# Start of the modulation phase: splitting the load of the small row vectors, and sending some w_ada pieces through plain fp32 matmuls

A Trainium2 kernel in Tile, reviewed for correctness before it was run.

## The reference

~~~python
import math
import jax, jax.numpy as jnp
from jax import lax
import numpy as np
D_MODEL = 1024
BATCH = 1
SEQ = 1024
DEPTH = 1
GRID_W = 64
CTX_LEN = 256
BLK = 128
WINDOW = 128
ROPE_BASE = 10000.0
EPS = 1e-6
NEG = -1e30
A_HEADS = 8
A_KV = 2
A_DH = 64
B_GROUPS = 4
B_DG = 64
B_CHUNK = 128
C_HEADS = 4
C_DQ = 32
C_DV = 64
D_MIX = A_HEADS * A_DH + B_GROUPS * B_DG + C_HEADS * C_DV
OFF_AQ = 0
OFF_AK = OFF_AQ + A_HEADS * A_DH
OFF_AV = OFF_AK + A_KV * A_DH
OFF_BU = OFF_AV + A_KV * A_DH
OFF_BV = OFF_BU + B_GROUPS * B_DG
OFF_CQ = OFF_BV + B_GROUPS * B_DG
OFF_CK = OFF_CQ + C_HEADS * 2 * C_DQ
OFF_CV = OFF_CK + C_HEADS * 2 * C_DQ
D_IN = OFF_CV + C_HEADS * C_DV
MOE_GROUPS = 4
MOE_PER_GROUP = 4
N_EXPERTS = MOE_GROUPS * MOE_PER_GROUP
MOE_TOPK = 2
D_EXPERT = 512
kernel_name = 'hybrid_parallel_group_dit_block'
def rmsnorm(x, g):
    xf = x.astype(jnp.float32)
    y = xf * lax.rsqrt(jnp.mean(xf * xf, axis=-1, keepdims=True) + EPS)
    return (y * g.astype(jnp.float32)).astype(x.dtype)
def axial_rope(x, rows, cols):
    dh = x.shape[-1]
    n = dh // 4
    inv = ROPE_BASE ** (-jnp.arange(n, dtype=jnp.float32) / n)
    xf = x.astype(jnp.float32)
    def rot(xp, pos):
        ang = pos[:, None] * inv
        cs = jnp.cos(ang)[None, :, None, :]
        sn = jnp.sin(ang)[None, :, None, :]
        x1, x2 = xp[..., :n], xp[..., n:]
        return jnp.concatenate([x1 * cs - x2 * sn, x1 * sn + x2 * cs], axis=-1)
    out = jnp.concatenate([rot(xf[..., :2 * n], rows), rot(xf[..., 2 * n:], cols)], axis=-1)
    return out.astype(x.dtype)
def _sink_probs(scores, sink):
    m = sink
    for s in scores:
        m = jnp.maximum(m, jnp.max(s, axis=-1, keepdims=True))
    es = [jnp.exp(s - m) for s in scores]
    den = jnp.exp(sink - m)
    for e in es:
        den = den + jnp.sum(e, axis=-1, keepdims=True)
    return [e / den for e in es]
def window_sink_attn(q, k, v, kc, vc, sink):
    Bn, S, Hq, dh = q.shape
    Hkv = k.shape[2]
    G = Hq // Hkv
    nb = S // BLK
    scale = dh ** -0.5
    qb = q.reshape(Bn, nb, BLK, Hkv, G, dh)
    def band(t):
        tp = jnp.pad(t, ((0, 0), (BLK, BLK), (0, 0), (0, 0))).reshape(Bn, nb + 2, BLK, Hkv, dh)
        return jnp.concatenate([tp[:, :-2], tp[:, 1:-1], tp[:, 2:]], axis=2)
    kb, vb = band(k), band(v)
    s_loc = jnp.einsum('bnqhgd,bnkhd->bnhgqk', qb, kb).astype(jnp.float32) * scale
    bi = jnp.arange(nb)[:, None, None]
    qpos = bi * BLK + jnp.arange(BLK)[None, :, None]
    kpos = (bi - 1) * BLK + jnp.arange(3 * BLK)[None, None, :]
    mask = (jnp.abs(kpos - qpos) <= WINDOW) & (kpos >= 0) & (kpos < S)
    s_loc = jnp.where(mask[None, :, None, None], s_loc, NEG)
    s_ctx = jnp.einsum('bnqhgd,bchd->bnhgqc', qb, kc).astype(jnp.float32) * scale
    p_loc, p_ctx = _sink_probs([s_loc, s_ctx], sink.astype(jnp.float32).reshape(Hkv, G, 1, 1))
    o = (jnp.einsum('bnhgqk,bnkhd->bnqhgd', p_loc.astype(v.dtype), vb)
         + jnp.einsum('bnhgqc,bchd->bnqhgd', p_ctx.astype(v.dtype), vc))
    return o.reshape(Bn, S, Hq * dh)
def ctx_sink_attn(qc, kc, vc, sink):
    Bn, L, Hq, dh = qc.shape
    Hkv = kc.shape[2]
    G = Hq // Hkv
    qg = qc.reshape(Bn, L, Hkv, G, dh)
    s = jnp.einsum('bqhgd,bkhd->bhgqk', qg, kc).astype(jnp.float32) * dh ** -0.5
    (p,) = _sink_probs([s], sink.astype(jnp.float32).reshape(Hkv, G, 1, 1))
    o = jnp.einsum('bhgqk,bkhd->bqhgd', p.astype(vc.dtype), vc)
    return o.reshape(Bn, L, Hq * dh)
def chunk_gmlp(u, v, ws, bs, gtok):
    Bn, L, _ = u.shape
    nc = L // B_CHUNK
    u = jax.nn.gelu(u).reshape(Bn, nc, B_CHUNK, B_GROUPS, B_DG)
    vf = jax.nn.gelu(v).astype(jnp.float32).reshape(Bn, nc, B_CHUNK, B_GROUPS, B_DG)
    mu = jnp.mean(vf, axis=-1, keepdims=True)
    var = jnp.mean(jnp.square(vf - mu), axis=-1, keepdims=True)
    vn = ((vf - mu) * lax.rsqrt(var + EPS) * gtok.astype(jnp.float32)).astype(u.dtype)
    s = jnp.einsum('gpq,bnqgd->bnpgd', ws, vn) + bs.T[:, :, None]
    return (u * s).reshape(Bn, L, B_GROUPS * B_DG)
def _diff_core(q1, q2, k1, k2, v, lam):
    scale = C_DQ ** -0.5
    p1 = jax.nn.softmax(jnp.einsum('bqhd,bkhd->bhqk', q1, k1).astype(jnp.float32) * scale, axis=-1)
    p2 = jax.nn.softmax(jnp.einsum('bqhd,bkhd->bhqk', q2, k2).astype(jnp.float32) * scale, axis=-1)
    w = p1 - lam * p2
    return jnp.einsum('bhqk,bkhe->bqhe', w.astype(v.dtype), v)
def diff_attn(q1, q2, k1, k2, v, lam):
    Bn, Lq, H, dq = q1.shape
    nb = Lq // BLK
    qb1 = q1.reshape(Bn, nb, BLK, H, dq).swapaxes(0, 1)
    qb2 = q2.reshape(Bn, nb, BLK, H, dq).swapaxes(0, 1)
    out = lax.map(lambda qs: _diff_core(qs[0], qs[1], k1, k2, v, lam), (qb1, qb2))
    return out.swapaxes(0, 1).reshape(Bn, Lq, H, v.shape[-1])
def diff_out(o, gsub, lam_init):
    Bn, L, H, dv = o.shape
    return (rmsnorm(o, gsub) * (1.0 - lam_init)).reshape(Bn, L, H * dv)
def token_mixers(h, hc, w_in, w_out, sink, ws, bs, gtok, gsub, lam, lam_init, rows, cols, ctx_out):
    Bn, S, _ = h.shape
    Lc = hc.shape[1]
    p = h @ w_in
    def heads(lo, hi, n, d):
        return p[..., lo:hi].reshape(Bn, S, n, d)
    def cproj(lo, hi, n, d):
        return (hc @ w_in[:, lo:hi]).reshape(Bn, Lc, n, d)
    qa = axial_rope(heads(OFF_AQ, OFF_AK, A_HEADS, A_DH), rows, cols)
    ka = axial_rope(heads(OFF_AK, OFF_AV, A_KV, A_DH), rows, cols)
    va = heads(OFF_AV, OFF_BU, A_KV, A_DH)
    ka_c = cproj(OFF_AK, OFF_AV, A_KV, A_DH)
    va_c = cproj(OFF_AV, OFF_BU, A_KV, A_DH)
    ya = window_sink_attn(qa, ka, va, ka_c, va_c, sink)
    yb = chunk_gmlp(p[..., OFF_BU:OFF_BV], p[..., OFF_BV:OFF_CQ], ws, bs, gtok)
    qd = axial_rope(heads(OFF_CQ, OFF_CK, 2 * C_HEADS, C_DQ), rows, cols).reshape(Bn, S, C_HEADS, 2, C_DQ)
    kd = axial_rope(heads(OFF_CK, OFF_CV, 2 * C_HEADS, C_DQ), rows, cols).reshape(Bn, S, C_HEADS, 2, C_DQ)
    vd = heads(OFF_CV, D_IN, C_HEADS, C_DV)
    kd_c = cproj(OFF_CK, OFF_CV, 2 * C_HEADS, C_DQ).reshape(Bn, Lc, C_HEADS, 2, C_DQ)
    vd_c = cproj(OFF_CV, D_IN, C_HEADS, C_DV)
    k1 = jnp.concatenate([kd_c[..., 0, :], kd[..., 0, :]], axis=1)
    k2 = jnp.concatenate([kd_c[..., 1, :], kd[..., 1, :]], axis=1)
    vall = jnp.concatenate([vd_c, vd], axis=1)
    yc = diff_out(diff_attn(qd[..., 0, :], qd[..., 1, :], k1, k2, vall, lam), gsub, lam_init)
    y = jnp.concatenate([ya, yb, yc], axis=-1) @ w_out
    if not ctx_out:
        return y, None
    ya_c = ctx_sink_attn(cproj(OFF_AQ, OFF_AK, A_HEADS, A_DH), ka_c, va_c, sink)
    yb_c = chunk_gmlp(hc @ w_in[:, OFF_BU:OFF_BV], hc @ w_in[:, OFF_BV:OFF_CQ], ws, bs, gtok)
    qd_c = cproj(OFF_CQ, OFF_CK, 2 * C_HEADS, C_DQ).reshape(Bn, Lc, C_HEADS, 2, C_DQ)
    yc_c = diff_out(diff_attn(qd_c[..., 0, :], qd_c[..., 1, :], kd_c[..., 0, :], kd_c[..., 1, :], vd_c, lam), gsub, lam_init)
    y_c = jnp.concatenate([ya_c, yb_c, yc_c], axis=-1) @ w_out
    return y, y_c
def hier_moe(h, w_rg, b_rg, w_re, b_re, w_gate, w_up, w_down):
    Bn, L, D = h.shape
    t = h.reshape(-1, D)
    pg = jax.nn.softmax((t @ w_rg).astype(jnp.float32) + b_rg.astype(jnp.float32), axis=-1)
    ptop, gsel = lax.top_k(pg, 1)
    le = ((t @ w_re).astype(jnp.float32) + b_re.astype(jnp.float32)).reshape(-1, MOE_GROUPS, MOE_PER_GROUP)
    le_g = jnp.sum(le * jax.nn.one_hot(gsel[:, 0], MOE_GROUPS, dtype=jnp.float32)[:, :, None], axis=1)
    lv, li = lax.top_k(le_g, MOE_TOPK)
    w = jax.nn.softmax(lv, axis=-1) * ptop
    eid = gsel * MOE_PER_GROUP + li
    gates = jnp.sum(jax.nn.one_hot(eid, N_EXPERTS, dtype=jnp.float32) * w[..., None], axis=1)
    y = jnp.zeros(t.shape, jnp.float32)
    for e in range(N_EXPERTS):
        he = jax.nn.silu(t @ w_gate[e]) * (t @ w_up[e])
        y = y + gates[:, e:e + 1] * (he @ w_down[e]).astype(jnp.float32)
    return y.astype(h.dtype).reshape(Bn, L, D)
def setup_inputs(seed: int = 0) -> dict:
    key = jax.random.key(seed)
    ks = jax.random.split(key, 32)
    def nrm(k, shape, s):
        return jax.random.normal(k, shape, jnp.float32) * s
    D = D_MODEL
    return {
        'x': nrm(ks[0], (BATCH, SEQ, D), 1.0),
        'c': nrm(ks[1], (BATCH, D), 1.0),
        'ctx': nrm(ks[2], (BATCH, CTX_LEN, D), 1.0),
        'c_ctx': nrm(ks[3], (D,), 1.0),
        'w_ada': nrm(ks[4], (DEPTH, D, 6 * D), 0.2 * D ** -0.5),
        'b_ada': nrm(ks[5], (DEPTH, 6 * D), 0.01),
        'g_mix': 1.0 + nrm(ks[6], (DEPTH, D), 0.01),
        'w_in': nrm(ks[7], (DEPTH, D, D_IN), D ** -0.5),
        'sink': nrm(ks[8], (DEPTH, A_HEADS), 0.5),
        'ws_tok': nrm(ks[9], (DEPTH, B_GROUPS, B_CHUNK, B_CHUNK), B_CHUNK ** -0.5),
        'bs_tok': 1.0 + nrm(ks[10], (DEPTH, B_GROUPS, B_CHUNK), 0.02),
        'g_tok': 1.0 + nrm(ks[11], (DEPTH, B_GROUPS, B_DG), 0.01),
        'lam_q1': nrm(ks[12], (DEPTH, C_DQ), 0.1),
        'lam_k1': nrm(ks[13], (DEPTH, C_DQ), 0.1),
        'lam_q2': nrm(ks[14], (DEPTH, C_DQ), 0.1),
        'lam_k2': nrm(ks[15], (DEPTH, C_DQ), 0.1),
        'g_sub': 1.0 + nrm(ks[16], (DEPTH, C_DV), 0.01),
        'w_out': nrm(ks[17], (DEPTH, D_MIX, D), D_MIX ** -0.5),
        'g_ffn': 1.0 + nrm(ks[18], (DEPTH, D), 0.01),
        'w_rg': nrm(ks[19], (DEPTH, D, MOE_GROUPS), D ** -0.5),
        'b_rg': nrm(ks[20], (DEPTH, MOE_GROUPS), 0.01),
        'w_re': nrm(ks[21], (DEPTH, D, N_EXPERTS), D ** -0.5),
        'b_re': nrm(ks[22], (DEPTH, N_EXPERTS), 0.01),
        'w_gate': nrm(ks[23], (DEPTH, N_EXPERTS, D, D_EXPERT), D ** -0.5),
        'w_up': nrm(ks[24], (DEPTH, N_EXPERTS, D, D_EXPERT), D ** -0.5),
        'w_down': nrm(ks[25], (DEPTH, N_EXPERTS, D_EXPERT, D), D_EXPERT ** -0.5),
        'g_final': 1.0 + nrm(ks[26], (D,), 0.01),
    }
def reference(x, c, ctx, c_ctx, w_ada, b_ada, g_mix, w_in, sink, ws_tok, bs_tok, g_tok,
              lam_q1, lam_k1, lam_q2, lam_k2, g_sub, w_out, g_ffn, w_rg, b_rg, w_re, b_re,
              w_gate, w_up, w_down, g_final):
    S = x.shape[1]
    ROWS = S // GRID_W
    rows = jnp.repeat(jnp.arange(ROWS, dtype=jnp.float32), GRID_W)
    cols = jnp.broadcast_to(jnp.arange(GRID_W, dtype=jnp.float32)[None, :], (ROWS, GRID_W)).reshape(-1)
    xc = ctx
    for l in range(DEPTH):
        last = l == DEPTH - 1
        mod = jax.nn.silu(c) @ w_ada[l] + b_ada[l]
        modc = jax.nn.silu(c_ctx) @ w_ada[l] + b_ada[l]
        sh1, sc1, gt1, sh2, sc2, gt2 = jnp.split(mod[:, None, :], 6, axis=-1)
        csh1, csc1, cgt1, csh2, csc2, cgt2 = jnp.split(modc[None, None, :], 6, axis=-1)
        lam_init = 0.8 - 0.6 * math.exp(-0.3 * l)
        lam = (jnp.exp(jnp.sum(lam_q1[l].astype(jnp.float32) * lam_k1[l].astype(jnp.float32)))
               - jnp.exp(jnp.sum(lam_q2[l].astype(jnp.float32) * lam_k2[l].astype(jnp.float32))) + lam_init)
        h = rmsnorm(x, g_mix[l]) * (1.0 + sc1) + sh1
        hc = rmsnorm(xc, g_mix[l]) * (1.0 + csc1) + csh1
        y, y_c = token_mixers(h, hc, w_in[l], w_out[l], sink[l], ws_tok[l], bs_tok[l], g_tok[l],
                              g_sub[l], lam, lam_init, rows, cols, not last)
        x = x + gt1 * y
        h2 = rmsnorm(x, g_ffn[l]) * (1.0 + sc2) + sh2
        x = x + gt2 * hier_moe(h2, w_rg[l], b_rg[l], w_re[l], b_re[l], w_gate[l], w_up[l], w_down[l])
        if not last:
            xc = xc + cgt1 * y_c
            hc2 = rmsnorm(xc, g_ffn[l]) * (1.0 + csc2) + csh2
            xc = xc + cgt2 * hier_moe(hc2, w_rg[l], b_rg[l], w_re[l], b_re[l], w_gate[l], w_up[l], w_down[l])
    return rmsnorm(x, g_final)
_drawn_inputs = setup_inputs
def setup_inputs(seed=0):
    import zlib
    import numpy as np
    out = dict(_drawn_inputs(seed))
    spreads = {}
    factors = {'ctx': 4.906,
     'c_ctx': 5.163,
     'b_ada': 6.364,
     'g_mix': 8.0,
     'sink': 8.0,
     'bs_tok': 8.0,
     'g_tok': 8.0,
     'lam_q1': 64.0,
     'lam_k1': 8.0,
     'lam_q2': 8.0,
     'lam_k2': 8.0,
     'g_sub': 8.0,
     'g_ffn': 8.0,
     'b_rg': 8.0,
     'b_re': 25.726,
     'g_final': 30.957}
    for name, (base, spread) in spreads.items():
        noise = np.random.default_rng([zlib.crc32(name.encode()), seed]).standard_normal(out[name].shape)
        drawn = base * np.exp(spread * noise) if base else spread * noise
        out[name] = __import__('jax').numpy.asarray(drawn.astype(out[name].dtype))
    for name, factor in factors.items():
        out[name] = (out[name] * factor).astype(out[name].dtype)
    return out
~~~

## The kernel before

This version passed the check below.

Parts that the change does not touch are left out, as marked.

~~~python
import math
from contextlib import ExitStack
import numpy as np
import concourse.bass as bass
import concourse.tile as tile
from concourse import mybir
from concourse._compat import with_exitstack
from concourse.masks import make_identity
F32 = mybir.dt.float32
F32R = mybir.dt.float32r
BF = mybir.dt.bfloat16
I32 = mybir.dt.int32
AF = mybir.ActivationFunctionType
OP = mybir.AluOpType
AX = mybir.AxisListType
PSUM = bass.MemoryType.PSUM
D = 1024
SEQ = 1024
CTX = 256
KD = D // 128
NT = SEQ // 128
NC_T = CTX // 128
EPS = 1e-6
KEYS = {}
SLOW, SLOWA = (2, 4, 6, 8, 10, 14, 16, 18, 20, 22, 24, 26, 28, 30), ((0, 4), (1, 1), (1, 2), (1, 3), (1, 4), (2, 2), (2, 3), (3, 1), (3, 3), (5, 0), (5, 1), (5, 2), (5, 3), (6, 0), (6, 2), (6, 3), (7, 1), (7, 3), (9, 1), (9, 2), (9, 3), (10, 0), (10, 2), (10, 3), (11, 2), (11, 4), (12, 2), (13, 2), (13, 3), (14, 1), (14, 2), (14, 4), (15, 0), (15, 4))
SHIFT = dict(weight=0.000291, ae=-858.79, af=-29721.2, ah=-37410, al=610.22, am=482.41, ap=1217.85, aph=-594.85,
             apl=-16920.8, at=2.44, c0=-335.75, cb=569.1, ce=-704.63, cj=-20453.7, cm=-991.15, cp=1.93, cs=-55994.2,
             ct=650.55, cv=-221, d1=-60016.7, d2=393.4, d3=-32485.4, f1=-851.48, f2=-14469.6, hn=1616.94,
             ho=-2941.09, k0e=-14433.7, k0h=-25612, k0l=-13650, k0t=-30113.2, kae=2968.94, kah=2398.94, kal=-17121.3,
# ... lines 30 to 39 left out
XG, AH = (24, 28), 5
FIN, FINF, LATE = 480, 4, 1
NW, NR, NF, NH = 19, 4, 4, 2
POOLED = (5, 15)
STRIDE = 1408
CAPS = [320, 192, 192, 192, 192, 192] + [128] * 7 + [64] * 3
AGAIN, LAGR = (0, 3, 4), 8.8
FIRST = 2
POOLED0, SLOWH = (6, 9, 10, 11, 13, 15, 18, 19), (3,)
CUT, EARLY, EARLY_SIZES = 6, 192, [128, 64]
ORDER = [0, 9, 13, 8, 3, 10, 4, 5, 1, 6, 14, 2, 7, 15, 12, 11]
DBG = []
STOP = None
class Plan:
    LAT = 0.04
    RESULT = dict(PE=0.17, ACT=0.11, DVE=0.08, POOL=0.04, SP=0.0)
    WINDOW, LITTLE, MUCH = 3.4133, 0.5, 0.92
    def __init__(self, rings):
        self.rings, self.steps, self.W, self.R, self.slot, self.taken, self.dma = rings, [], {}, {}, {}, {}, []
        self.port = []
    def add(self, engine, us, key, run, r=(), w=(), after=(), dma=None, port=False):
        i = len(self.steps)
        self.dma.append(dma if dma is None or isinstance(dma, tuple) else (dma, 1.2, 0.8))
# ... lines 63 to 69 left out
    def order(self):
        n, weight = len(self.steps), self.shift["weight"]
        rank = [weight * (s[2][0] + self.shift.get(s[2][1], 0.0)) for s in self.steps]
        deps, allocs, succ = [set() for _ in range(n)], [None] * n, [[] for _ in range(n)]
        for i, (_, _, _, _, r, w, after) in enumerate(self.steps):
            for v in r:
                deps[i].update(x for x in self.W.get(v, ()) if x != i)
# ... lines 77 to 91 left out
        def room(i):
            best, engine = None, self.steps[i][0]
            for s, v in enumerate(held[allocs[i][0]]):
                users = self.R.get(v, []) + self.W.get(v, [])
                if all(begin[x] is not None for x in users):
# ... lines 97 to 100 left out
        def roll():
            share = clock["busy"] / self.WINDOW
            if clock["full"] and share < self.LITTLE:
                clock["full"] = False
            elif not clock["full"] and share > self.MUCH:
                clock["full"] = True
# ... lines 107 to 121 left out
        while ready:
            best = None
            for i in ready:
# ... lines 125 to 128 left out
                if best is not None and t + rank[i] > best[0]:
                    continue
                s = None
                if allocs[i]:
                    rm = room(i)
                    if rm is None:
                        continue
                    t, s = max(t, rm[0]), rm[1]
                c = (t + rank[i], i, t, s)
# ... lines 138 to 171 left out
def block_kernel(ctx: ExitStack, tc: tile.TileContext, A, out):
    nc = tc.nc
    def dump(name, ap):
        if name in DBG:
            d = nc.dram_tensor("dbg_" + name, list(ap.shape), F32, kind="ExternalOutput").ap()
            nc.sync.dma_start(d, ap)
    consts = ctx.enter_context(tc.tile_pool(name="consts", bufs=1))
    dram = ctx.enter_context(tc.tile_pool(name="dram", bufs=1, space=bass.MemoryType.DRAM))
    ident = consts.tile([128, 128], F32)
    make_identity(nc, ident)
    table = dram.tile([16 * STRIDE, 2], F32)
    h2d = dram.tile([SEQ, D], F32)
    accd = dram.tile([SEQ, D], F32)
    mrow = dram.tile([4, D], F32)
    bud = dram.tile([128, NT, 256], F32)
    extrad = dram.tile([32, 2], I32)
    rc = ctx.enter_context(tc.tile_pool(name="rc", bufs=1))
    tokid = rc.tile([128, NT], I32)
    nc.gpsimd.iota(tokid, pattern=[[128, NT]], base=0, channel_multiplier=1)
    estep = rc.tile([128, 16], F32)
    nc.gpsimd.iota(estep, pattern=[[STRIDE, 16]], base=0, channel_multiplier=0, allow_small_or_imprecise_dtypes=True)
    w4 = rc.tile([128, 4], F32)
    nc.gpsimd.iota(w4, pattern=[[-1, 4]], base=4, channel_multiplier=0, allow_small_or_imprecise_dtypes=True)
    selsum = rc.tile([128, 16], F32)
    nc.vector.memset(selsum, 0.0)
    pA = ExitStack()
    projA = pA.enter_context(tc.tile_pool(name="projA", bufs=1))
    kv = projA.tile([128, 2560], F32, tag="kv", name="kv")
    ka = kv[:, 0:1280].rearrange("p (c n) -> p c n", c=10)
    va = kv[:, 1280:2560].rearrange("p (c n) -> p c n", c=10)
    bu = projA.tile([128, NT, 256], F32, tag="bu", name="bu")
    yc = projA.tile([128, NT, 256], F32, tag="yc", name="yc")
    shared = projA.tile([128, 4096], F32, tag="shared", name="hctx")
    pC = ExitStack()
    projC = pC.enter_context(tc.tile_pool(name="projC", bufs=1))
    kc = projC.tile([128, 4, 10, 64], F32)
    vc = [projC.tile([128, n, 256], F32, tag=t, name=t) for n, t in ((8, "vc"), (2, "vcB"))]
    qc = projC.tile([128, 4, NT, 64], F32, tag="qc", name="qc")
    bv = yc
    with ExitStack() as p1:
        hpool = p1.enter_context(tc.tile_pool(name="hpool", bufs=1))
        hH = hpool.tile([128, KD, SEQ], F32R)
        hL = hpool.tile([128, KD, SEQ], F32R)
        hc = shared.rearrange("p (a k t) -> p a k t", a=2, k=KD).bitcast(F32R)
        wraw = p1.enter_context(tc.tile_pool(name="wraw", bufs=6))
        wspl = p1.enter_context(tc.tile_pool(name="wspl", bufs=9))
        rope = p1.enter_context(tc.tile_pool(name="rope", bufs=1))
        work = p1.enter_context(tc.tile_pool(name="work1", bufs=2))
        psA = p1.enter_context(tc.tile_pool(name="psA", bufs=3, space=PSUM))
        def split_piece(w, slow=False):
            h = wspl.tile([128, 512], F32R, name="wh")
            l = wspl.tile([128, 512], F32R, name="wl")
# ... lines 224 to 229 left out
        early = (early * 2)[:32]
        def load_piece(c0, k, src="w_in"):
            w = early.pop(0) if early else wraw.tile([128, 512], F32, name="wr")
            nc.sync.dma_start(w, A[src][0, k * 128:(k + 1) * 128, c0:c0 + 512])
            return w
        def load_group(c0):
            return [split_piece(load_piece(c0, k)) for k in range(KD)]
        with ExitStack() as p0:
            stage = p0.enter_context(tc.tile_pool(name="stage", bufs=2))
            psT = p0.enter_context(tc.tile_pool(name="psT", bufs=2, space=PSUM))
            psM = p0.enter_context(tc.tile_pool(name="psM", bufs=2, space=PSUM))
            ahead = [load_piece(0, k, "w_ada") for k in range(AH)]
            rows = stage.tile([48, 128], F32, bufs=1)
            nc.sync.dma_start(rows[0:8], A["c"].rearrange("a (k p) -> (a k) p", p=128))
            nc.sync.dma_start(rows[8:16], A["c_ctx"].rearrange("(k p) -> k p", p=128))
            nc.sync.dma_start(rows[16:32], A["b_ada"][0:1, 0:2048].rearrange("a (k p) -> (a k) p", p=128))
            nc.sync.dma_start(rows[32:40], A["g_mix"].rearrange("a (k p) -> (a k) p", p=128))
            nc.sync.dma_start(rows[40:44], A["bs_tok"][0])
            nc.sync.dma_start(rows[44:48], A["bs_tok"][0])
            pr = psT.tile([128, 512], F32, name="pT")
            nc.tensor.transpose(pr[:, :48], rows, ident[:48, :48])
            cols = consts.tile([128, 48], F32)
            nc.vector.tensor_copy(cols, pr[:, :48])
            cs = consts.tile([128, 16], F32)
            nc.scalar.activation(cs, cols[:, 0:16], AF.Silu)
            cs2 = cs.rearrange("p (j k) -> p k j", j=2)
            csx = stage.tile([128, KD, 4], F32R, bufs=1)
            nc.vector.tensor_copy(csx[:, :, 0:2], cs2)
            nc.vector.tensor_sub(csx[:, :, 2:4], cs2, f32(csx[:, :, 0:2]))
            def load_x(tt):
                x = stage.tile([128, D], F32, name="x")
                src = A["ctx"][0, tt * 128:(tt + 1) * 128] if tt < 2 else A["x"][0, (tt - 2) * 128:(tt - 1) * 128]
                nc.sync.dma_start(x, src)
                junk = stage.tile([128, D], BF, name="junk", bufs=1)
                st = stage.tile([128, 4], F32, name="st", bufs=3)
                nc.scalar.activation(junk, x, AF.Square, accum_out=st[:, 0:1])
                nc.vector.tensor_scalar(st[:, 1:2], st[:, 0:1], 1.0 / D, EPS, op0=OP.mult, op1=OP.add)
                nc.scalar.activation(st[:, 2:3], st[:, 1:2], AF.Sqrt)
                nc.vector.reciprocal(st[:, 3:4], st[:, 2:3])
                nc.vector.tensor_scalar(x, x, st[:, 3:4], None, op0=OP.mult)
                return x
            pc = psA.tile([128, 512], F32, name="acc")
            mcol = consts.tile([128, 2, 16], F32)
            acol = consts.tile([128, 2, KD], F32)
            xs = {}
            def take_x(i):
                if i in XG:
                    xs[len(xs)] = load_x(len(xs))
            for g in range(4):
                pm = psM.tile([4, 512], F32, name="pm")
                for k in range(KD):
                    take_x(g * KD + k)
                    h, l = split_piece(ahead.pop(0) if ahead else load_piece(g * 512, k, "w_ada"))
                    turns = [(pm, csx[:, k, :], h), (pm[0:2], csx[:, k, 0:2], l)]
                    for i, (o, c, x) in enumerate(turns if k < KD - 1 else turns[::-1]):
                        nc.tensor.matmul(o, lhsT=c, rhs=x, start=(k + i == 0), stop=(k + i == KD))
                if g == 3:
                    raw_c = []
                    for k in range(KD):
                        take_x(4 * KD + k)
                        raw_c.append((load_piece(1536, k), k % 2 == 1))
                mr = stage.tile([4, 512], F32, name="mr", tag="hf", bufs=1)
                nc.vector.tensor_copy(mr, pm)
                for n in range(4):
                    nc.tensor.transpose(pc[:, g * 16 + n * 4:g * 16 + n * 4 + 4], mr[:, n * 128:(n + 1) * 128], ident[:4, :4])
                chunk = slice(g * 4, g * 4 + 4)
                parts = pc[:, g * 16:g * 16 + 16].rearrange("p (n i j) -> p i j n", i=2, j=2)
                nc.vector.tensor_tensor(mcol[:, :, chunk], parts[:, 0],
                                        cols[:, None, 16 + g * 4:20 + g * 4].to_broadcast([128, 2, 4]), op=OP.add)
                nc.vector.tensor_add(mcol[:, :, chunk], mcol[:, :, chunk], parts[:, 1])
                if g > 1:
                    kk = slice(g * 4 - 8, g * 4 - 4)
                    nc.vector.scalar_tensor_tensor(acol[:, :, kk], mcol[:, :, chunk], 1.0,
                                                   cols[:, None, 24 + g * 4:28 + g * 4].to_broadcast([128, 2, 4]),
                                                   op0=OP.add, op1=OP.mult)
            tab = rope.tile([128, NT, 192], F32)
            nc.vector.tensor_copy(tab[:, 0, 0:1], acol[:, 0, 0:1])
            nc.sync.dma_start(tab, A["rope"])
            for tt in range(10):
                x = xs[tt] if tt in xs else load_x(tt)
                j = 1 if tt < 2 else 0
                for half in range(2):
                    pt = psT.tile([128, 512], F32, name="pT")
                    for i in range(4):
                        k = half * 4 + i
                        nc.tensor.transpose(pt[:, i * 128:(i + 1) * 128], x[:, k * 128:(k + 1) * 128], ident)
                    hf = stage.tile([128, 4, 128], F32, name="hf", tag="hf", bufs=1)
                    for i in range(4):
# ... lines 318 to 320 left out
                    if tt + half == 0:
                        group_c = [split_piece(*w) for w in raw_c]
                    if tt < 2:
                        dh = hc[:, 0, half * 4:half * 4 + 4, tt * 128:(tt + 1) * 128]
# ... lines 325 to 331 left out
        def rotate(dst, p, t, dh, off):
# ... lines 333 to 336 left out
            t2 = work.tile([128, 512], F32, name="rt")[:, :heads * dh]
# ... lines 338 to 351 left out
        def project(tt, W, n0, n1):
            acc = psA.tile([128, 512], F32, name="acc")
            for k in range(KD):
                if tt < 2:
                    a, b = (hc[:, i, k, tt * 128:(tt + 1) * 128] for i in range(2))
                else:
                    a, b = (x[:, k, (tt - 2) * 128:(tt - 1) * 128] for x in (hH, hL))
                nc.tensor.matmul(acc[:, n0:n1], lhsT=a, rhs=W[k][0][:, n0:n1], start=(k == 0), stop=False)
                nc.tensor.matmul(acc[:, n0:n1], lhsT=a, rhs=W[k][1][:, n0:n1], start=False, stop=False)
                nc.tensor.matmul(acc[:, n0:n1], lhsT=b, rhs=W[k][0][:, n0:n1], start=False, stop=(k == KD - 1))
            return acc
        modp = p1.enter_context(tc.tile_pool(name="modp", bufs=2))
        psR = p1.enter_context(tc.tile_pool(name="psR", bufs=1, space=PSUM))
        ones_c = consts.tile([128, 1], F32R)
        nc.vector.tensor_scalar(ones_c, ident[:, 0:1], 0.0, 1.0, op0=OP.mult, op1=OP.add)
        fill = modp.tile([128, STRIDE // 8, 2], F32, name="sq2", tag="sq", bufs=1)
        nc.gpsimd.memset(fill, 0.0)
        nc.gpsimd.memset(fill.bitcast(I32)[:, :, 0], 4 * SEQ)
        nc.sync.dma_start(table.rearrange("(p j) c -> p j c", p=128), fill)
        def mod_row(j):
            c0 = 2048 + j * 512
            acc = psR.tile([128, 512], F32, name="macc", bufs=2)
            for k in range(KD):
                w = modp.tile([128, 512], F32, name="mw", bufs=3)
                nc.sync.dma_start(w, A["w_ada"][0, k * 128:(k + 1) * 128, c0:c0 + 512])
                if k == 0:
                    nc.vector.tensor_scalar(acc, w, cs[:, k:k + 1], None, op0=OP.mult)
                else:
                    nc.vector.scalar_tensor_tensor(acc, w, cs[:, k:k + 1], acc, op0=OP.mult, op1=OP.add)
            br = work.tile([1, 512], F32, name="br", tag="rt")
            nc.sync.dma_start(br, A["b_ada"][0:1, c0:c0 + 512])
            p = psR.tile([1, 512], F32, name="pr")
            h, l = (modp.tile([128, 512], F32R, name=n, bufs=1) for n in ("mh", "ml"))
            nc.scalar.activation(h, acc, AF.Copy)
            nc.vector.tensor_sub(l, acc, f32(h))
            nc.tensor.matmul(p, lhsT=ones_c, rhs=h, start=True, stop=False)
            nc.tensor.matmul(p, lhsT=ones_c, rhs=l, start=False, stop=True)
            nc.vector.tensor_add(br, br, p)
            if j // 2 == 2:
                gr = work.tile([1, 512], F32, name="gr", tag="rt")
# ... lines 392 to 394 left out
        gt = modp.tile([128, 256], F32, bufs=1)
        nc.sync.dma_start(gt, bcast_rows(A["g_tok"], 256))
        gst = modp.tile([128, 4, 32], F32, bufs=1)
        def gate_stats(t):
# ... lines 399 to 403 left out
            sq = modp.tile([128, 256], F32, name="sq", bufs=1)
            nc.scalar.activation(sq, bv[:, t, :], AF.Square)
            nc.vector.tensor_reduce(gst[:, 1, c], sq.rearrange("p (g d) -> p g d", g=4), axis=AX.X, op=OP.add)
        def gate():
            wsr = modp.tile([128, 4, 128], F32, name="mw", bufs=3)
            nc.sync.dma_start(wsr, A["ws_tok"][0].rearrange("g p q -> p g q"))
            wsT = modp.tile([128, 512], F32, name="wsT", tag="mw", bufs=3)
            pt = psR.tile([128, 512], F32, name="pr")
            for g in range(4):
                nc.tensor.transpose(pt[:, g * 128:(g + 1) * 128], wsr[:, g, :], ident)
            nc.vector.tensor_copy(wsT, pt)
            nc.vector.tensor_scalar(gst[:, 1, :], gst[:, 1, :], 1.0 / 64, EPS, op0=OP.mult, op1=OP.add)
# ... lines 416 to 420 left out
            for g in range(4):
                ps = psR.tile([128, 512], F32, name="pr")
                nc.tensor.matmul(ps, lhsT=wsT[:, g * 128:(g + 1) * 128], rhs=bv[:, :, g * 64:(g + 1) * 64],
                                 start=True, stop=True)
                nc.vector.scalar_tensor_tensor(bu[:, :, g * 64:(g + 1) * 64], ps.rearrange("p (t d) -> p t d", t=NT),
                                               cols[:, 40 + g:41 + g], bu[:, :, g * 64:(g + 1) * 64],
                                               op0=OP.add, op1=OP.mult)
        W = group_c
# ... lines 429 to 437 left out
        W = nxt
# ... lines 439 to 450 left out
        W = nxt
# ... lines 452 to 461 left out
        qa = projA.tile([128, 4096], F32, tag="shared", name="qa").rearrange("p (t n) -> p t n", t=NT)
        W = nxt
# ... lines 464 to 471 left out
    if "mrow" in DBG:
        d = nc.dram_tensor("dbg_mrow", [4, D], F32, kind="ExternalOutput").ap()
# ... lines 474 to 481 left out
    with ExitStack() as p2:
        one = p2.enter_context(tc.tile_pool(name="one2", bufs=1))
        work = p2.enter_context(tc.tile_pool(name="work2", bufs=2))
        psS = p2.enter_context(tc.tile_pool(name="psS", bufs=1, space=PSUM))
        lv = one.tile([128, 4, 32], F32)
        for i, n in enumerate(("lam_q1", "lam_k1", "lam_q2", "lam_k2")):
            nc.sync.dma_start(lv[:, i, :], bcast_rows(A[n], 32))
        lp = one.tile([128, 2, 32], F32)
        ls = one.tile([128, 4], F32)
# ... lines 491 to 494 left out
        mhalf = one.tile([128, 8], F32)
        nc.gpsimd.memset(mhalf, -0.5)
        nlam = one.tile([128, 1], F32)
# ... lines 498 to 500 left out
        gs = one.tile([128, 64], F32)
        nc.sync.dma_start(gs, bcast_rows(A["g_sub"], 64))
        nc.vector.tensor_scalar(gs, gs, 1.0 - lam_init, None, op0=OP.mult)
        nsink = one.tile([128, 8], F32)
        sink = one.tile([128, 8], F32)
        nc.sync.dma_start(sink, bcast_rows(A["sink"], 8))
        nc.vector.tensor_scalar(nsink, sink, -1.0, None, op0=OP.mult)
        identb = one.tile([128, 128], BF)
        nc.vector.tensor_copy(identb, ident)
        jp = one.tile([128, 128], I32)
        nc.gpsimd.iota(jp, pattern=[[1, 128]], base=0, channel_multiplier=-1)
        mprev = one.tile([128, 128], BF)
        mnext = one.tile([128, 128], BF)
        nc.vector.tensor_scalar(mprev, jp, 0.0, -1e30, op0=OP.is_lt, op1=OP.mult)
        nc.vector.tensor_scalar(mnext, jp, 0.0, -1e30, op0=OP.is_gt, op1=OP.mult)
        KA = one.tile([128, 2, 2, 1280], F32R)
        VS = one.tile([128, 10, 2, 128], F32R)
        va3 = va.rearrange("p c (k d) -> p c k d", k=2)
        rings = dict(SC=[psS.tile([128, 1536], F32, name="SC")], SA=[psS.tile([128, 1024], F32, name="SA")],
                     T=[psS.tile([128, 512], F32, name=f"T{i}") for i in range(3)])
        for name, n, width, dt in (("PT", 5, 512, F32), ("P0", 2, 1280, F32), ("P1", 2, 1280, F32), ("PH", 4, 512, F32R),
                                   ("PL", 4, 512, F32R), ("QC", 3, 512, F32R), ("QA", 3, 512, F32R), ("nat", 3, 512, F32R),
                                   ("natA", 2, 1024, F32R), ("KC", 2, 2560, F32R), ("PG", 1, 2560, F32)):
            rings[name] = [one.tile([128, width], dt, name=f"{name}{i}") for i in range(n)]
        rings["PG"].append(kv)
        spare = projA.tile([128, 2048], F32R, tag="bu", name="spare")
        for i, name in enumerate(("PH", "PL") * 2):
            rings[name].append(spare[:, i * 512:(i + 1) * 512])
        plan = Plan({name: len(x) for name, x in rings.items()})
# ... lines 530 to 532 left out
        def transposes(T, src, n):
            pt = buf(T)
            for i in range(n):
                nc.tensor.transpose(pt[:, i * 128:(i + 1) * 128], src(i), ident)
        def copy(engine, dst, src):
            if engine == "ACT":
# ... lines 539 to 550 left out
        def stack(v, src, dst_value, dst, key, engines, prio):
            eh, el, ee = engines
            T = ("T", v)
# ... lines 554 to 568 left out
        def query_piece(h, s, engines, prio):
            V = ("QC", h, s)
            def dst(engine, pt):
                copy(engine, buf(V), pt)
            stack(("nat", "q", h, s), qc[:, h, 2 * s:2 * s + 2, :], V, dst, False, engines, prio)
        scored, raws = [], {}
        K = dict(evC="ACT", evK="ACT", evQ="ACT")
        K.update(KEYS)
        GRP = ((0, 4), (4, 8), (8, 10))
        NU = 32
        def diff_unit(u, K):
# ... lines 580 to 585 left out
            def row_max(j):
                if j == 0:
                    small[0] = work.tile([128, 8], F32, name="st", bufs=8)
# ... lines 589 to 611 left out
            if u in SLOW:
                add("POOL", 1.42, (u, "cs"), scaled, r=[("rc", u)], w=[("P1", u)], port=True)
                add("POOL", 2.88, (u, "cj"), joined, r=[("P1", u)], w=[("P0", u)], port=True)
            else:
                add("DVE", 1.47, (u, "cb"), combine, r=[("rc", u), ("P1", u)], w=[("P0", u)], port=True)
            for g, (c0, c1) in enumerate(GRP):
                n = c1 - c0
                b = u + g * 0.2
                T, PT = ("T", u, g), ("PT", u, g)
# ... lines 621 to 624 left out
            O = ("T", "o", u)
            def mix():
                for g, (c0, c1) in enumerate(GRP):
                    for c in range(c0, c1):
                        nc.tensor.matmul(buf(O)[:, 0:64], lhsT=buf(("PT", u, g))[:, (c - c0) * 128:(c - c0 + 1) * 128],
# ... lines 630 to 633 left out
        def head_norm(h, u):
# ... lines 635 to 643 left out
            def sums():
                s = z["s"] = work.tile([128, 8], F32, name="hn")
# ... lines 646 to 654 left out
            add(e, us, prio, lambda: eng.tensor_tensor(y, y, gs[:, None, :].to_broadcast([128, NT, 64]), op=OP.mult),
                w=[("hy", h)], port=True)
        ahead = {}
        def key_piece_a(q, prio):
            v = ("natA", "k", q)
# ... lines 660 to 662 left out
            add("ACT", 0.52, (prio, "kah"), lambda: copy("ACT", view(0), src), r=["kv"], w=[v])
            ahead[0] = add("DVE", 0.6, (prio, "kal"), lambda: sub("DVE", view(1), src, f32(view(0))), r=["kv"], w=[v], port=True)
            for c in range(2):
                T = ("T", "ka", q, c)
# ... lines 667 to 674 left out
        def window_tile(t, K):
# ... lines 676 to 679 left out
            b = 4 * t
            add("POOL", 0.68, (b, "qah"), lambda: copy("POOL", view(0), src), w=[v], after=[ahead[max(t - 1, 0)]], port=True)
            add("POOL", 1.25, (b, "qal"), lambda: sub("POOL", view(1), src, f32(view(0))), w=[v], port=True)
            for kv_ in range(2):
                window_group(t, kv_, K)
        def window_group(t, kv_, K):
# ... lines 686 to 695 left out
            TQ, Q = ("T", "qa", g), ("QA", g)
# ... lines 697 to 700 left out
            def scores(i):
# ... lines 702 to 704 left out
                L = S[:, 512:512 + nl]
                for x in range(2):
                    nc.tensor.matmul(L, lhsT=q, rhs=KA[:, kv_, x, 256 + b0 * 128:256 + b1 * 128], start=(x == 0), stop=False,
                                     skip_group_check=True)
                if b0 < t:
                    nc.tensor.matmul(L[:, 0:128], lhsT=identb, rhs=mprev, start=False, stop=True, skip_group_check=True)
                if b1 > t + 1:
                    nc.tensor.matmul(L[:, nl - 128:nl], lhsT=identb, rhs=mnext, start=False, stop=True, skip_group_check=True)
            def row_max(i):
                if i == 0:
                    z["st"] = work.tile([128, 6, 4], F32, name="ast", bufs=3)
# ... lines 716 to 723 left out
            for i in range(4):
                k = b + i * 0.5
                ahead[t] = add("PE", 0.79, (k, "sc"), lambda i=i: scores(i), r=[Q] + [("KA", q) for q in needs], w=[("SA", g, i)])
                add("DVE", 0.31 + 1.04e-3 * n, (k, "am"), lambda i=i: row_max(i), r=[("SA", g, i)], w=[("nm", g, i)])
                add("ACT", 0.23 + 0.84e-3 * n, (k, "ae"), lambda i=i: exp(i), r=[("SA", g, i), ("nm", g, i)],
# ... lines 729 to 745 left out
            for c in range(last + 1):
                k = b + c * 0.3
                T, H, L = ("T", "a", g, c), ("PH", g, c), ("PL", g, c)
# ... lines 749 to 751 left out
                if (g, c) in SLOWA:
                    F = ("PT", "a", g, c)
# ... lines 754 to 759 left out
            O = ("T", "oa", g)
            def mix():
                turns = [(0, 0)] + [(1, c) for c in range(last + 1)] + [(0, c) for c in range(1, last + 1)]
                for x, c in turns:
                    kt = c if c < 2 else 2 + b0 + c - 2
                    nc.tensor.matmul(buf(O)[0:128 - 64 * x], lhsT=VS[:, kt, kv_, 64 * x:128], rhs=buf((("PH", "PL")[x], g, c)),
# ... lines 766 to 770 left out
            def cross():
                o = out4()
                tmp = z["tmp"] = work.tile([128, 2, 128], F32, name="otmp", bufs=1)
# ... lines 774 to 805 left out
        for i in range(9):
            def piece(i=i):
                n, k = divmod(i, KD)
                dst = flat["kc"][:, i * 512:(i + 1) * 512] if i < 5 else flat["qc"][:, (i - 5) * 512:(i - 4) * 512]
                nc.sync.dma_start(dst, A["w_out"][0, k * 128:(k + 1) * 128, n * 512:(n + 1) * 512])
            last = max(x for h in range(4) if h == i - 5 or 640 * h < i * 512 + 512 <= 2560 for x in raws["kq"[i > 4], h])
            add("SP", 0.5, (32, "wo"), piece, after=[last])
        with tc.manual_schedule():
            plan.emit()
# ... lines 815 to 822 left out
    WHY = "computed on the chip within these bounds"
    SP, POOL = mybir.EngineType.SP, mybir.EngineType.Pool
    with ExitStack() as p4:
        one = p4.enter_context(tc.tile_pool(name="one4", bufs=1, reuse_waits="tile"))
        work = p4.enter_context(tc.tile_pool(name="work4", bufs=2, reuse_waits="tile"))
        psF = p4.enter_context(tc.tile_pool(name="psF", bufs=1, space=PSUM))
# ... lines 829 to 833 left out
        def tiles(name, width, n, dt=F32, pool=one):
            return [pool.tile([128, width], dt, name=f"{name}{i}") for i in range(n)]
        rings = dict(IX=tiles("IX", 2, 24), F=tiles("F", 1024, NF) + cut("kc", 1024, 2))
        WX = tiles("WX", 1024, NW - 16, F32R)
        rings.update(
            R=tiles("R", 512, NR) + over(projC, "vcB", 512, 1, 512, dt=F32) + cut("kv", 512, 1, 2048) +
            cut("kc", 512, 1, 2048), C=tiles("C", 1024, 1) + cut("kv", 1024, 2), XP=tiles("XP", 2048, 2, F32R), he=tiles("he", 512, NH),
            W=tiles("W", 1024, 16, F32R) + WX + over(projC, "vc", 1024, 2, 2048) + over(projA, "bu", 1024, 2, 2048) + over(projC, "qc", 1024, 2, 2048) +
            over(projA, "shared", 1024, 4, 4096) + over(projA, "yc", 1024, 2, 2048),
            A=tiles("A", 512, 6, pool=psF), T=tiles("T", 512, 2, pool=psF))
# ... lines 844 to 853 left out
        def place(b):
# ... lines 855 to 857 left out
            if tag not in late:
                late[tag] = pool.tile([128, total], dt, tag=tag, name="late_" + tag)
# ... lines 860 to 873 left out
        wr = one.tile([128, KD, 20], F32)
        rb = one.tile([128, 20], F32)
        jp = one.tile([128, 128], I32)
        tri = one.tile([128, 128], BF)
        ones = one.tile([128, 128], BF)
# ... lines 879 to 892 left out
        def slab(value, key, src, r=(), engine="DVE"):
            R = ("R",) + value
# ... lines 895 to 897 left out
        def three(acc, ah, al, w, first, last):
            nc.tensor.matmul(acc, lhsT=ah, rhs=w[:, 0:512], start=first, stop=False)
            nc.tensor.matmul(acc, lhsT=ah, rhs=w[:, 512:1024], start=False, stop=False)
            nc.tensor.matmul(acc, lhsT=al, rhs=w[:, 0:512], start=False, stop=last)
        def turn(T, src, n, rows=128):
            for i in range(n):
                nc.tensor.transpose(buf(T)[:, i * rows:(i + 1) * rows], src(i), ident[:rows, :rows])
        for i in range(16):
            n, k = divmod(i, KD)
            v = ("W", "wo", n, k)
            if i < 9:
# ... lines 909 to 916 left out
        lgs = one.tile([128, NT, 20], F32)
        gap_ = one.tile([128, 2], F32)
        cnt = one.tile([128, 16], F32)
        ie = one.tile([128, 16], F32)
        q16 = one.tile([128, 16, 16], F32)
        q2 = one.tile([128, 16, 16], F32)
        order = one.tile([128, 16], F32)
        scnt = one.tile([128, 16], F32)
        def small(shape, name, dt=F32, bufs=2):
            return work.tile(shape, dt, name=name, bufs=bufs)
# ... lines 927 to 934 left out
        mhalf = one.tile([128, 1], F32)
        nc.gpsimd.memset(mhalf, -0.5)
        eps_ = one.tile([128, 1], F32)
# ... lines 938 to 940 left out
        def out_tile(t):
            b = TILE * t
            X, Y, YB, TY, Hn, HT = ("F", "x", t), ("XP", "y", t), ("he", "yb", t), ("T", "y", t), ("F", "h", t), ("F", "hT", t)
            z = {}
            rows = slice(t * 128, t * 128 + 128)
            load(1.39, (b - 14, "x"), lambda: buf(X), lambda: A["x"][0, t * 128:(t + 1) * 128], [X],
                 after=[chain["h2", t - 2]] if t > 1 else [])
# ... lines 948 to 960 left out
            for n in range(2):
                acc = ("A", "o", t, n)
                for k in range(KD):
                    add("PE", 0.684, (b + 5.2 * n + 0.65 * k, "o"), lambda n=n, k=k, acc=acc: three(
                        buf(acc), buf(Y)[:, k * 128:(k + 1) * 128], buf(Y)[:, 1024 + k * 128:1024 + (k + 1) * 128],
                        buf(("W", "wo", n, k)), k == 0, k == KD - 1), r=[Y, ("W", "wo", n, k)], w=[acc])
                c = slice(n * 512, n * 512 + 512)
                k = b + 5.2 * n + 5.2
# ... lines 969 to 977 left out
            k = b + 12
            add("SP", 0.45, (k, "ox"), lambda: nc.sync.dma_start(accd[rows], buf(X)), r=[X, ("x1", t, 0), ("x1", t, 1)], w=[("acc", t)], dma=1.39)
            def inverse():
                nc.gpsimd.tensor_add(z["st"][:, 2:3], z["st"][:, 0:1], z["st"][:, 1:2])
# ... lines 982 to 987 left out
            add(es, us, (k, "oi"), lambda eng_s=eng_s: eng_s.tensor_add(buf(Hn), buf(Hn), const("sh2")), r=[("C", "sh2")], w=[Hn], port=True)
            chain["h2", t] = add("SP", 0.45, (k, "ox"), lambda: nc.sync.dma_start(h2d[rows], buf(Hn)), r=[Hn], w=[("h2d", t)], dma=1.39)
            H2 = Hn
            if t in AGAIN:
                H2 = ("F", "h2", t)
                k += LAGR
                load(1.39, (k, "hr"), lambda: buf(H2), lambda: h2d[rows], [H2], r=[("h2d", t)],
                     after=[chain["lg", t - 1]] if t else [])
            for a in range(2):
                T = ("T", "h", t, a)
# ... lines 998 to 1001 left out
            LG, PP = ("A", "lg", t), ("A", "pp", t)
            def logits():
                for k in range(KD):
                    nc.tensor.matmul(buf(LG)[:, :20], lhsT=buf(HT)[:, k * 128:(k + 1) * 128], rhs=wr[:, k, :], start=(k == 0),
                                     stop=(k == KD - 1))
            chain["lg", t] = add("PE", 1.72, (k, "ol"), logits, r=[HT], w=[LG])
            lg = lgs[:, t, :]
# ... lines 1009 to 1038 left out
            def places():
                nc.tensor.matmul(buf(PP)[:, :16], lhsT=tri, rhs=z["sel"][:, 0, :], start=True, stop=False)
                nc.tensor.matmul(buf(PP)[:, :16], lhsT=ones, rhs=z["sel"][:, 1, :], start=False, stop=True)
            def gates():
                wt, g4 = z["wt"], z["g4"]
# ... lines 1044 to 1079 left out
        oi = rc.tile([128, 16], I32)
        oi0 = rc.tile([128, 1], I32)
        lead = one.tile([128, 16], F32)
# ... lines 1083 to 1125 left out
        nxi = rc.tile([128, 1], I32)
        NB2 = ("A", "cnt", 1)
        caps = one.tile([128, 16], F32)
        for r, c in enumerate(CAPS):
            nc.gpsimd.memset(caps[:, r:r + 1], float(c))
        i11 = one.tile([128, 11], F32)
        nc.gpsimd.iota(i11, pattern=[[128, 11]], base=0, channel_multiplier=0, allow_small_or_imprecise_dtypes=True)
        i32f = one.tile([128, 32], F32)
        nc.gpsimd.iota(i32f, pattern=[[1, 32]], base=0, channel_multiplier=0, allow_small_or_imprecise_dtypes=True)
        exi = rc.tile([128, 32, 2], I32)
        EXT = ("F", "ext")
        cum = one.tile([128, 17], F32)
        nbl = one.tile([128, 16], F32)
        ex = one.tile([128, 3, 32], F32)
# ... lines 1140 to 1184 left out
        E_ = {}
# ... lines 1186 to 1198 left out
        SKIP = dict(bounds_check=SEQ - 1, oob_is_err=False)
        class Block:
            def __init__(self, m):
                self.m = m
            def index(self, slot, ix):
                self.ix = ix[:self.m]
                self.off = bass.IndirectOffsetOnAxis(ap=self.ix.bitcast(I32)[:, 0:1], axis=0)
                nc.sync.dma_start(self.ix, table[bass.ds(slot, self.m), :])
            def gather(self, dst, src, rows=SEQ):
                nc.gpsimd.indirect_dma_start(out=dst[:self.m], out_offset=None, in_=src[0:rows, :], in_offset=self.off, **SKIP)
            def scatter(self, dst, src, **kw):
                nc.gpsimd.indirect_dma_start(out=dst, out_offset=self.off, in_=src[:self.m], in_offset=None, **SKIP, **kw)
# ... lines 1211 to 1216 left out
            def turn(self, T, src, c0, n):
                for i in range(n):
                    nc.tensor.transpose(T[:, i * self.m:(i + 1) * self.m], src[:self.m, (c0 + i) * 128:(c0 + i + 1) * 128],
                                        ident[:self.m, :self.m])
            def parts(self, store, n):
                m = self.m
# ... lines 1223 to 1231 left out
            def product(self, store, n, k, acc, w, first, last):
# ... lines 1233 to 1239 left out
                def rest():
                    nc.tensor.matmul(acc[0:64], lhsT=v[:, 0:64], rhs=w[k][:, 512:1024], start=False, stop=False)
                for f in ((rest, main) if last else (main, rest)):
                    f()
# ... lines 1244 to 1247 left out
            def silu(self, he, acc):
                nc.scalar.activation(he[:self.m], acc[:self.m], AF.Silu)
            def times_up(self, he, acc):
                nc.vector.scalar_tensor_tensor(he[:self.m], acc[:self.m], self.ix[:, 1:2], he[:self.m], op0=OP.mult, op1=OP.mult)
# ... lines 1252 to 1258 left out
        def expert_block(j, r, m, slot, early, late, key, kd):
            B = Block(m)
            half = m == 64
            XG, XP, HP, HE, YE = ("F", "xg", j), ("XP", "x", j), ("W", "hp", j), ("he", "h", j), ("F", "ye", j)
# ... lines 1263 to 1269 left out
            for a in range(8 // nt):
                T = ("T", "x", j, a)
# ... lines 1272 to 1275 left out
            us = 0.456 if half else 0.684
            for x, name in enumerate("gu"):
                acc, TMP = ("A", name, j), (HE if x == 0 else ("he", "u", j))
                for i in range(8):
# ... lines 1280 to 1291 left out
            T = ("T", "h", j)
# ... lines 1293 to 1314 left out
            XA, ST, J = ("F", "xa", j), ("st", j), ("he", "fj", "e", j)
# ... lines 1316 to 1329 left out
        def final_tile(t, key):
# ... lines 1331 to 1334 left out
            J, ST = ("he", "fj", t), ("bst", t)
# ... lines 1336 to 1356 left out
        SLABS = [("g", i) for i in range(8)] + [("u", i) for i in range(8)] + [("d", i) for i in range(8)]
# ... lines 1358 to 1386 left out
        def extra_block(e, slot):
            B = Block(128)
            R, W, F = rings["R"], rings["W"], rings["F"]
            XP, HE, g2, T = rings["XP"][0], rings["he"][0], const("gt2"), rings["T"]
            own = [place(w) for w in W]
            HP, XA = own[24], F[2]
# ... lines 1393 to 1430 left out
_INS = ['x', 'c', 'ctx', 'c_ctx', 'w_ada', 'b_ada', 'g_mix', 'w_in', 'sink', 'ws_tok', 'bs_tok', 'g_tok',
# ... lines 1432 to 1445 left out
def kernel(**inputs):
# ... lines 1447 to 1452 left out
    for n, a in given.items():
        arrays[f"in_{n}_dram"] = a
        args[n] = nc.dram_tensor(f"in_{n}_dram", a.shape, mybir.dt.from_np(a.dtype), kind="ExternalInput").ap()
    out = nc.dram_tensor("out_0_dram", (1, SEQ, D), F32, kind="ExternalOutput").ap()
# ... lines 1457 to 1461 left out
~~~

## The change

The change shortens the path to the first modulation matmul. Only `c` and `c_ctx` are loaded at the start, on the scalar queue, and silu reads their transpose straight from PSUM. The bias, norm-gain and token-bias rows move into `other_rows()`, which is issued once the matmul stream is running. Every fourth `w_ada` piece skips the high/low split and goes through one fp32 matmul against `csf`, a zero-padded four-column copy of silu, which relieves the engines that do the splitting.

~~~diff
--- before.py
+++ after.py
@@ -238,25 +238,32 @@
             stage = p0.enter_context(tc.tile_pool(name="stage", bufs=2))
             psT = p0.enter_context(tc.tile_pool(name="psT", bufs=2, space=PSUM))
             psM = p0.enter_context(tc.tile_pool(name="psM", bufs=2, space=PSUM))
             ahead = [load_piece(0, k, "w_ada") for k in range(AH)]
-            rows = stage.tile([48, 128], F32, bufs=1)
-            nc.sync.dma_start(rows[0:8], A["c"].rearrange("a (k p) -> (a k) p", p=128))
-            nc.sync.dma_start(rows[8:16], A["c_ctx"].rearrange("(k p) -> k p", p=128))
-            nc.sync.dma_start(rows[16:32], A["b_ada"][0:1, 0:2048].rearrange("a (k p) -> (a k) p", p=128))
-            nc.sync.dma_start(rows[32:40], A["g_mix"].rearrange("a (k p) -> (a k) p", p=128))
-            nc.sync.dma_start(rows[40:44], A["bs_tok"][0])
-            nc.sync.dma_start(rows[44:48], A["bs_tok"][0])
+            cols = consts.tile([128, 48], F32)
+            cs = consts.tile([128, 16], F32)
+            rows = stage.tile([16, 128], F32, bufs=1)
+            nc.scalar.dma_start(rows[0:8], A["c"].rearrange("a (k p) -> (a k) p", p=128))
+            nc.scalar.dma_start(rows[8:16], A["c_ctx"].rearrange("(k p) -> k p", p=128))
             pr = psT.tile([128, 512], F32, name="pT")
-            nc.tensor.transpose(pr[:, :48], rows, ident[:48, :48])
-            cols = consts.tile([128, 48], F32)
-            nc.vector.tensor_copy(cols, pr[:, :48])
-            cs = consts.tile([128, 16], F32)
-            nc.scalar.activation(cs, cols[:, 0:16], AF.Silu)
+            nc.tensor.transpose(pr[:, :16], rows, ident[:16, :16])
+            nc.scalar.activation(cs, pr[:, 0:16], AF.Silu)
             cs2 = cs.rearrange("p (j k) -> p k j", j=2)
             csx = stage.tile([128, KD, 4], F32R, bufs=1)
             nc.vector.tensor_copy(csx[:, :, 0:2], cs2)
             nc.vector.tensor_sub(csx[:, :, 2:4], cs2, f32(csx[:, :, 0:2]))
+            csf = stage.tile([128, KD, 4], F32, bufs=1)
+            nc.gpsimd.memset(csf, 0.0)
+            nc.vector.tensor_copy(csf[:, :, 0:2], cs2)
+            def other_rows():
+                more = stage.tile([32, 128], F32, bufs=1)
+                nc.sync.dma_start(more[0:16], A["b_ada"][0:1, 0:2048].rearrange("a (k p) -> (a k) p", p=128))
+                nc.sync.dma_start(more[16:24], A["g_mix"].rearrange("a (k p) -> (a k) p", p=128))
+                nc.sync.dma_start(more[24:28], A["bs_tok"][0])
+                nc.sync.dma_start(more[28:32], A["bs_tok"][0])
+                pr = psT.tile([128, 512], F32, name="pT")
+                nc.tensor.transpose(pr[:, :32], more, ident[:32, :32])
+                nc.vector.tensor_copy(cols[:, 16:48], pr[:, :32])
             def load_x(tt):
                 x = stage.tile([128, D], F32, name="x")
                 src = A["ctx"][0, tt * 128:(tt + 1) * 128] if tt < 2 else A["x"][0, (tt - 2) * 128:(tt - 1) * 128]
                 nc.sync.dma_start(x, src)
@@ -278,12 +285,17 @@
             for g in range(4):
                 pm = psM.tile([4, 512], F32, name="pm")
                 for k in range(KD):
                     take_x(g * KD + k)
-                    h, l = split_piece(ahead.pop(0) if ahead else load_piece(g * 512, k, "w_ada"))
-                    turns = [(pm, csx[:, k, :], h), (pm[0:2], csx[:, k, 0:2], l)]
-                    for i, (o, c, x) in enumerate(turns if k < KD - 1 else turns[::-1]):
-                        nc.tensor.matmul(o, lhsT=c, rhs=x, start=(k + i == 0), stop=(k + i == KD))
+                    if (g, k) == (1, 0):
+                        other_rows()
+                    piece = ahead.pop(0) if ahead else load_piece(g * 512, k, "w_ada")
+                    if k % 4 == 3:
+                        nc.tensor.matmul(pm, lhsT=csf[:, k, :], rhs=piece, start=False, stop=(k == KD - 1))
+                        continue
+                    h, l = split_piece(piece)
+                    nc.tensor.matmul(pm, lhsT=csx[:, k, :], rhs=h, start=(k == 0), stop=False)
+                    nc.tensor.matmul(pm[0:2], lhsT=csx[:, k, 0:2], rhs=l, start=False, stop=False)
                 if g == 3:
                     raw_c = []
                     for k in range(KD):
                         take_x(4 * KD + k)
~~~

## The check

The check is the build for the chip, then a run in the instruction-level simulator with its race detector on. The run must end, and the outputs must be finite and agree with the reference within bounds. The ways it can end:

A. it passes
B. a data race: two accesses to the same memory (SBUF, PSUM or DRAM) that nothing orders, a PSUM bank conflict among them
C. a semaphore race: a wait that different increments can meet, or an increment or clear that is not ordered with a wait and can change what the wait sees
D. deadlock or hang: instructions wait on each other for ever, whether the build finds the cycle, the simulator stops, or the run times out
E. NaN or inf turns up in an output or on the way
F. wrong values: finite, but they differ from the reference by more than the check allows
G. a read of memory that was never written or still holds another tile's data, or an access out of bounds
H. the build refuses the kernel: no space, an operand or instruction that the hardware rules do not allow, or a check of the builder such as low-precision accumulation
I. the chip stops the program with an error

## The review, before the run

**`cols`: who writes it, who reads it, and in which order.** This is the riskiest place. The old code filled all 48 columns with `nc.vector.tensor_copy(cols, pr[:, :48])` before the `g` loop. The new code has one writer, `nc.vector.tensor_copy(cols[:, 16:48], pr[:, :32])`, inside `other_rows()`. That function is called under `if (g, k) == (1, 0):`.

The readers are in the tail of each `g` trip, which the change leaves alone. They are the bias add with `cols[:, None, 16 + g * 4:20 + g * 4]` and, for `g > 1`, the gain with `cols[:, None, 24 + g * 4:28 + g * 4]`.

Trip by trip:
- `g = 0`: k runs 0..7 and the call condition is false each time. The tail then copies `pm`, transposes it into `pc`, and adds `cols[:, 16:20]`. Nothing has written `cols` by then.
- `g = 1`: at k = 0 `other_rows()` loads and writes `cols[:, 16:48]`. The tail reads 20:24, which is valid.
- `g = 2, 3`: the tails read 24:28 and 28:32 for the bias, and 32:36 and 36:40 for the gain. All are valid.

Dependencies follow program order, so the `g = 0` read and the later write form a write-after-read pair. The scheduler must keep the write behind the read and cannot repair the order.

`cols` lies in `consts` with `bufs=1` and is first written after this read. The read therefore touches a tile with no data, and possibly no slot. If it runs in the simulator, it finds NaN. That would enter `mcol[:, :, 0:4]`, the first four shift columns for both `c` and `c_ctx`, and spread through `h` and `hc`.

**Other uses of `cols`.** `cols[:, 0:16]` is no longer written. Its only visible reader was the silu, which now reads `pr[:, 0:16]`. `gate()` reads `cols[:, 40 + g:41 + g]`. The `more` layout puts b_ada at 16:32, g_mix at 32:40 and bs_tok at 40:48, so the numbering is preserved.

**`pm` accumulation.** The first matmul at k = 0 has `start=True` over all four rows. The `l` matmul adds to rows 0:2. The k = 3 and k = 7 matmuls use `csf[:, k, :]`, four columns wide, with columns 2:4 zeroed by `nc.gpsimd.memset(csf, 0.0)`. Rows 2 and 3 therefore gain zero. The stop at k = 7 covers the whole tile. The group has one start in its bank, as the PSUM page of the Trainium skill requires. Fp32 operands with a moving width of 512 already appear in `gate()`.

**Numerics.** One fp32 product replaces the three split terms and should lose nothing that matters.

**`csf` writers.** The Pool memset and the DVE copy overlap. Tile tracks that overlap and orders the copy second.

**Weight pieces.** `early` slots are reused through `(early * 2)[:32]`. The second DMA waits for the previous reader, now sometimes PE, through the tracked dependency. `wspl` serves 24 splits instead of 32, so its pressure falls.

**PSUM banks.** psA 3 + psT 2 + psM 2 = 7 of 8. The extra `pT` tile rotates in its ring of two and is released after the copy.

**Row loads.** Loading `rows` on the scalar queue is a plain copy without a cast, which that queue allows. The two DMAs fill partitions 0:8 and 8:16, all 16 rows of the transpose. `more` is filled 0:16, 16:24, 24:28 and 28:32, with no gap.

**SBUF.** `stage` grows from about 12,976 to 13,616 bytes per partition. The visible pools total about 211,700 of about 212,800 bytes. That fits, but narrowly, and lines are left out.

The least trusted place is the call at `(1, 0)` against the `g = 0` tail. The doubt left is how the fault is reported: as an unwritten read, as NaN, or by the scheduler.

A 2%, B 1%, C 1%, D 6%, E 17%, F 2%, G 62%, H 8%, I 1%

Forecast: G

## The result

The version read memory that it had not written, or went out of bounds.

~~~text
RuntimeError: Attempt to read data for sbuf tensor cols_130 (id: 21) accessed memory that's uninitialized
~~~

## The repair

A later version passed the same check. Against the failing version:

~~~diff
--- before.py
+++ after.py
@@ -280,19 +280,19 @@
             acol = consts.tile([128, 2, KD], F32)
             xs = {}
             def take_x(i):
                 if i in XG:
                     xs[len(xs)] = load_x(len(xs))
             for g in range(4):
                 pm = psM.tile([4, 512], F32, name="pm")
                 for k in range(KD):
                     take_x(g * KD + k)
-                    if (g, k) == (1, 0):
+                    if (g, k) == (0, 6):
                         other_rows()
                     piece = ahead.pop(0) if ahead else load_piece(g * 512, k, "w_ada")
                     if k % 4 == 3:
                         nc.tensor.matmul(pm, lhsT=csf[:, k, :], rhs=piece, start=False, stop=(k == KD - 1))
                         continue
                     h, l = split_piece(piece)
                     nc.tensor.matmul(pm, lhsT=csx[:, k, :], rhs=h, start=(k == 0), stop=False)
                     nc.tensor.matmul(pm[0:2], lhsT=csx[:, k, 0:2], rhs=l, start=False, stop=False)
                 if g == 3:
~~~

## Why

The fault is the place of one call. In the old code `nc.vector.tensor_copy(cols, pr[:, :48])` filled all 48 columns of `cols` before the loop `for g in range(4):` began. In the changed code the only visible writer is `nc.vector.tensor_copy(cols[:, 16:48], pr[:, :32])`. It sits inside `other_rows()`, which runs under `if (g, k) == (1, 0):`.

Each trip of `g` has, after its `k` loop, an add that reads `cols[:, None, 16 + g * 4:20 + g * 4]`. The code issues the accesses to `cols` in this order:

1. `g = 0`, `k = 0..7`: the condition is false every time, so nothing writes `cols`.
2. Tail of `g = 0`: the add reads columns 16 to 19, the `b_ada` terms of the first four 128-wide chunks.
3. `g = 1`, `k = 0`: `other_rows()` loads its rows, transposes them and writes columns 16 to 47.
4. Tails of `g = 1, 2, 3`: the reads of 20:24, 24:28 and 28:32 for the bias, and of 32:36 and 36:40 for the gain, all follow the write.

Step 2 thus reads a tile that has had no write at all, because silu now reads `pr[:, 0:16]` and columns 0 to 15 are no longer filled either. Automatic dependency tracking follows the order in which the code issues accesses. It sees a read followed by a later write, and that relation can only keep the write behind the read. No producer exists before the read for it to wait on. The tool's words fit this: "Attempt to read data for sbuf tensor cols_130 (id: 21) accessed memory that's uninitialized".

The message names the tensor, but neither the instruction nor the columns. The repair narrows it down, since it changes one line: `(1, 0)` becomes `(0, 6)`. Among the printed lines the only read of `cols` between those two points is the add in the tail of `g = 0`. `take_x` does nothing there, because `XG` is `(24, 28)`. With the call at `(0, 6)` the transpose and the copy into `cols[:, 16:48]` come before that add, and the add waits for them as an ordinary read after write.

This is a cure and not a silencing. The add now receives the real bias, and the repaired version passed the same check, the comparison with the reference included. A `memset` of `cols` before the loop would also have removed the message, but would have left the first four chunks of the shift without their bias (not run).

The value 6 is not needed for correctness. Any `k` from 0 to 7 in trip 0 puts the write before the tail (positions other than 6 not run). A late `k` places `other_rows()` after more of the first trip's matmuls in the code, which fits the aim of the change.

The rest of the change stands unaltered in the passing version and has nothing to do with the fault: the loads on the scalar queue, silu from PSUM, `csf`, the fp32 matmul at `k % 4 == 3`, the new start and stop flags, and the layout of `more`.

The message does not state the stage at which the read was refused; its wording reads like the simulator at the moment of the read. How `cols` came to have an address before its first write is not shown.

## On a chip

Yes, harm is to be expected: the add would take whatever bytes lay at columns 16 to 19 of `cols`, so the shift of the first 512 features would be wrong for both `c` and `c_ctx`, and with it everything computed from `hH`, `hL` and `hc`. This rests on the code alone. Nothing shown says that SBUF is cleared or that a chip detects such a read, and no chip run is shown.

## The review in hindsight

The review was right in cause and in letter. The deciding step was the walk through `g`: "`g = 0`: k runs 0..7 and the call condition is false each time", followed by "Nothing has written `cols` by then." It set the guard of the only writer against the tail of every trip instead of trusting that the rows would be in place "once the matmul stream is running". It also saw that the scheduler "must keep the write behind the read and cannot repair the order", which closed the escape that reordering might have saved the kernel.

One statement was less exact. "If it runs in the simulator, it finds NaN" describes a value spreading through `mcol`, whereas the tool stopped with an error that named the tensor. The review kept both outcomes open and weighted the refused read higher, so the forecast did not suffer.

The places it found safe (the numbering of `more`, the `pm` group, the zeroed columns of `csf`, the narrow SBUF total) are the same in the version that passed.

## What to carry to other kernels

When a load or an initialisation is moved into a loop under a condition on the trip, list every reader of its target by trip, and check that the first reader comes after the call in code order, tails of outer loops included. Automatic dependency tracking orders accesses as the code issues them: a read placed before its only writer gets no producer, and the later write is merely held behind it. When one full write of a tile is replaced by a partial one, check each column range again for its own writer and first reader.
